# A change to a kernel

A Trainium2 kernel in raw Bass. Each change is traced through the code before it is run; then its result is given, and at the end why.

## The inputs

From the reference program:

~~~python
D_MODEL = 1024
BATCH = 1
SEQ = 256
DEPTH = 1
RET_HEADS = 8
RET_DK = 64
RET_DV = 128
RET_CHUNK = 128
ROPE_BASE = 10000.0
SB_HEADS = 8
SB_DH = 64
SB_BLOCK = 128
PEER_HEADS = 8
N_KEYS = 128
N_EXPERTS = N_KEYS * N_KEYS
PEER_TOPK = 16
PEER_DKEY = 256
PEER_CHUNK = 128
EPS = 1e-6
RET_QK = RET_HEADS * RET_DK
RET_V = RET_HEADS * RET_DV
SB_W = SB_HEADS * SB_DH
IN_SIZES = (RET_QK, RET_QK, RET_V, RET_V, SB_W, SB_W, SB_W, D_MODEL, D_MODEL)
IN_WIDTH = sum(IN_SIZES)
DEPTH_2 = 2
CHUNK = 64
N_MIXERS = 2
N_A_LAYERS = (DEPTH_2 + 1) // 2
N_B_LAYERS = DEPTH_2 // 2
SGU_CHUNK = 2 * CHUNK
SGU_HALF = D_MODEL
SGU_GROUPS = 16
SGU_GROUP_DIM = SGU_HALF // SGU_GROUPS
RWKV_HEAD_DIM = 64
RWKV_HEADS = D_MODEL // RWKV_HEAD_DIM
DECAY_LORA = 64
AAA_LORA = 64
GATE_LORA = 160
GN_EPS = 64e-5
N_SHIFT_MIX = 6
FFN_DIM = 2816
CONV_WIDTH = 3
RMS_EPS = 1e-6
_drawn_inputs = setup_inputs
def setup_inputs(seed=0):
    out = dict(first_inputs(seed))
    for name, value in second_inputs(seed + 1).items():
        if name != "x":
            out[name + "_2"] = value
    return out
def setup_inputs(seed=0):
    import zlib
    import numpy as np
    out = dict(_drawn_inputs(seed))
    spreads = {}
    factors = {'ret_k_norm': 2.995,
     'ret_group_norm': 2.78,
     'sb_q_norm': 3.978,
     'sb_k_norm': 4.257,
     'sgu_b_in_2': 3.666,
     'sgu_g_v_2': 5.213,
     'rwkv_w1_2': 8.0,
     'rwkv_w2_2': 8.0,
     'rwkv_a0_2': 3.331,
     'rwkv_a1_2': 8.0,
     'rwkv_a2_2': 8.0,
     'rwkv_k_k_2': 3.266,
     'rwkv_ln_w_2': 3.01,
     'rwkv_ln_b_2': 7.784,
     'ffn_conv_b_2': 3.216}
    for name, (base, spread) in spreads.items():
        noise = np.random.default_rng([zlib.crc32(name.encode()), seed]).standard_normal(out[name].shape)
        drawn = base * np.exp(spread * noise) if base else spread * noise
        out[name] = __import__('jax').numpy.asarray(drawn.astype(out[name].dtype))
    for name, factor in factors.items():
        out[name] = (out[name] * factor).astype(out[name].dtype)
    return out
~~~

## The kernel

This version passes the check below. Parts that the changes do not touch are left out, as marked.

~~~python
import numpy as np
import concourse.bass as bass
from concourse import mybir
P = 128
D = 1024
KT = D // P
SEQ = 256
TC = SEQ // P
HEADS = 8
DK = 64
DV = 128
N_KEYS = 128
TOPK = 16
SLOTS = HEADS * TOPK
# ... lines 15 to 19 left out
EPS = 1e-6
GN_EPS = 64e-5
MASKED = -30000.0
# ... lines 23 to 28 stand in the diff
AX = mybir.AxisListType.X
RQ, RK, RV, SQ, SK, SV, RG, GA, GB = 0, 512, 1024, 2048, 2560, 3072, 3584, 4608, 5632
PROJ_W = 6656
CONST_PARTS = [("ident", 128), ("decay", HEADS * 256), ("cos", 64), ("sin", 64), ("stick_neg", 128),
# ... lines 33 to 35 left out
CONST_AT = {}
_at = 0
for _n, _w in CONST_PARTS:
    CONST_AT[_n] = (_at, _w)
    _at += _w
CONST_W = _at
# ... lines 42 to 47 left out
for _n, _w in PARAM_PARTS:
    PARAM_AT[_n] = _at
    _at += _w
# ... lines 51 to 56 stand in the diff
L_BSB = L_BRET + N_BRET
L_WOUT = L_BSB + N_BSB
L_WQ = L_WOUT + N_WOUT
L_PEER_END = L_WQ + N_WQ
L_SIN = L_PEER_END
L_WS = L_SIN + 4
L_SOUT = L_WS + 1
L_SGU_END = L_SOUT + 2
# ... lines 65 to 73 left out
        self.uses = [0] * 8
        self.at = {}
        self.next = 0
    def take(self, name):
        b = self.next
        self.next = (b + 1) % 8
        self.at[name] = (b, self.uses[b])
# ... lines 81 to 88 left out
    def sync(self):
        self.eng.wait_ge(self.sem, self.n)
# ... lines 91 to 93 left out
def build(nc, d_x, d_const, d_param, d_rows, d_ring, d_k12, d_u, d_v, d_up, d_down, d_brow, d_final, d_out, upto=99):
    plan = BankPlan()
    sems = {}
    def S(name):
        if name not in sems:
            sems[name] = nc.alloc_semaphore(name)
        return sems[name]
    base = (nc.sbuf_base + 31) // 32 * 32
    total = (nc.sbuf_base + nc.sbuf_bytes_remaining - base) // 4
    def view(name, at, shape, dt=F32):
        return nc.alloc_sbuf_tensor_at(name, [P] + list(shape), dt, offset=base + 4 * at)
    at = 0
# ... lines 106 to 113 left out
    const = keep("const", [CONST_W])
    param = keep("param", [PARAM_W])
    k12 = keep("k12", [2, 128])
    X = keep("X", [TC, D])
    XN = keep("XN", [TC, D])
# ... lines 119 to 124 stand in the diff
    at += 1536
    RING_AT = at
    ring = view("ring", RING_AT, [RING, SLOT_W])
    ARENA_AT = RING_AT + RING * SLOT_W
    BROW_W = 3072
    BROW_AT = total - BROW_W
    ARENA_W = BROW_AT - ARENA_AT
    DECAY_AT = CONST_AT["decay"][0]
    def C(name):
        a, w = CONST_AT[name]
        return const[:, a:a + w]
# ... lines 136 to 140 left out
    cos, sin = (C(n).rearrange("p (c f) -> p c f", c=TC) for n in ("cos", "sin"))
# ... lines 142 to 151 left out
    assert a <= total, (a, BROW_AT, ARENA_W, RING_AT, total)
    SP = view("SP", XN_AT, [4, 384])
    retT = view("retT", XT_AT, [HEADS, SEQ])
    mixT = view("mixT", XN_AT, [KT, SEQ])
    Y = proj[:, :, RQ:RQ + 1024]
    scr = proj[:, :, SQ:SQ + 1024]
# ... lines 158 to 169 stand in the diff
    top_i = view("top_i", a, [TC, 16, TOPK], U32)
    a += 512
    top_if = view("top_if", a, [TC, 16, TOPK])
    a += 512
    best = view("best", a, [TC, HEADS, TOPK])
    a += 256
    pos = view("pos", a, [TC, SLOTS], U32)
    a += 256
    pos12 = view("pos12", a, [2, TC, SLOTS], U32)
    a += 512
    pos12f = view("pos12f", a, [2, TC, SLOTS])
# ... lines 181 to 197 stand in the diff
    b_s = view("b_s", BROW_AT + 2048, [8, P])
    uT = view("uT", ARENA_AT, [KT, SEQ])
    vv = view("vv", ARENA_AT + 2048, [TC, D])
    yT = view("yT", ARENA_AT + 4096, [KT, SEQ])
    sq_junk = view("sq_junk", ARENA_AT + 6144, [TC, D])
# ... lines 203 to 227 left out
        view(n, kslot[i], [PAIRS, P]) for i, n in enumerate(("m_xd", "m_yd", "m_ex", "m_x2", "m_y2", "m_x4", "m_y4", "m_r")))
    ak, rb, rk_, btok, ktok = (
        view(n, w, [PAIRS, P]) for n, w in (("ak", XT_AT), ("rb", XT_AT + 1024), ("rk_", XN_AT), ("btok", XN_AT + 1024),
                                            ("ktok", ARENA_AT + 2048 * 5 + 1024)))
# ... lines 232 to 239 left out
    PS = [nc.alloc_psum_tensor(f"bank{b}", [P, 512], F32) for b in range(8)]
    filled = [S(f"bank{b}_filled") for b in range(8)]
    drained = [S(f"bank{b}_drained") for b in range(8)]
    ring_loaded = [S(f"ring{i}_loaded") for i in range(RING)]
    release = {}
    def wait_filled(eng, name):
        b, k = plan.at[name]
        eng.wait_ge(filled[b], k + 1)
        return PS[b]
    def wait_drained(eng, name):
        b, k = plan.at[name]
        eng.wait_ge(drained[b], k + 1)
    def drain(name, ins):
        ins.then_inc(drained[plan.at[name][0]], 1)
    def wait_x(eng, i):
        if i == 0:
            for c in range(TC):
                eng.wait_ge(S(f"x{c}_loaded"), 16)
# ... lines 258 to 265 left out
        else:
            eng.wait_ge(S("experts_added" if i == 2 else "ffn_added"), 4)
    def bc(ap, shape):
        return ap.to_broadcast([P] + list(shape))
    with nc.Block() as block:
        @block.tensor
        def _(pe):
# ... lines 273 to 405 left out
            for c in range(TC):
                for g in range(4):
                    o = fill(("ps", c, g))
                    for j in range(4):
# ... lines 410 to 469 stand in the diff
            pe.wait_ge(S("experts_added"), 4)
            for j in range(2):
                cols("su", L_SIN + j, j, XT)
            for j in range(2):
                rows("sv", L_SIN + 2 + j, j, XT)
# ... lines 475 to 490 left out
            def feed_forward(l):
                transposes_of_norm(3 + 2 * l)
                for b in range(8):
                    pe.wait_ge(drained[b], plan.uses[b])
# ... lines 495 to 497 left out
                def up(n, s, loaded, reuse):
                    if reuse is not None:
                        pe.wait_ge(S("up_used"), reuse)
                    pe.wait_ge(S(f"up{s}_loaded"), loaded)
# ... lines 502 to 508 left out
                def down(n, s, loaded, last=False):
                    pe.wait_ge(S("hT_ready"), n + 1 + base_)
                    pe.wait_ge(S(f"down{s}_loaded"), loaded)
# ... lines 512 to 690 left out
        def _(sp):
            def load(n):
# ... lines 693 to 696 left out
                sp.dma_start(ring[:, n % RING, :], d_ring[n]).then_inc(ring_loaded[n % RING], 16)
            for c in range(TC):
                sp.dma_start(X[:, c, :], d_x[c * P:(c + 1) * P, :]).then_inc(S(f"x{c}_loaded"), 16)
            sp.dma_start(const[:, :], d_const).then_inc(S("const_loaded"), 16)
            sp.dma_start(param[:, :], d_param).then_inc(S("param_loaded"), 16)
            sp.dma_start(qk_gain[:, :, :], d_rows).then_inc(S("gain_loaded"), 16)
            sp.dma_start(k12[:, :, :], d_k12).then_inc(S("k12_loaded"), 16)
# ... lines 704 to 736 stand in the diff
                        load(n)
            def feed_loads(l):
                def pair(n, s, free):
                    if free is not None:
                        sp.wait_ge(S("up_filled"), free)
                    sp.dma_start(ring[:, s, :], d_up[l][n]).then_inc(S(f"up{s}_loaded"), 16)
                    if free is not None:
                        sp.wait_ge(S("hT_used"), free)
                    sp.dma_start(ring[:, 2 + s, 0:2048], d_down[l][n]).then_inc(S(f"down{s}_loaded"), 16)
# ... lines 746 to 755 left out
            if upto >= 7:
                sp.wait_ge(S("up_filled"), FBLOCKS)
                sp.wait_ge(S("hT_used"), FBLOCKS)
                for n in range(L_R, L_END):
                    if n < L_R + RING:
                        sp.dma_start(ring[:, n % RING, :], d_ring[n]).then_inc(ring_loaded[n % RING], 16)
# ... lines 762 to 779 left out
            else:
                wait_x(sp, {1: 0, 2: 1, 3: 1, 4: 2, 5: 3, 6: 4, 7: 5}[upto])
                for c in range(TC):
                    sp.wait_ge(S(f"x{c}_loaded"), 16)
# ... lines 784 to 786 left out
        def _(act):
            A = nc.scalar.activation
            step = Steps(act, S("act_steps"))
            def norm_sums(i):
                wait_x(act, i)
                for c in range(TC):
                    A(XN[:, c, :], X[:, c, :], ACT.Square, accum_out=stat[:, 2 * i + c:2 * i + c + 1]).then_inc(S("norm_ss"), 1)
                act.wait_ge(S("norm_ms"), i + 1)
                A(stat[:, 16 + 2 * i:18 + 2 * i], stat[:, 16 + 2 * i:18 + 2 * i], ACT.Sqrt).then_inc(S("norm_sd"), 1)
            def norm_turned(i, gain):
                for b in (1, 3):
                    o = wait_filled(act, ("xt", i, b))
                    for m in range(2):
                        t = A(XT[:, 2 * b + m, :], o[:, m * SEQ:(m + 1) * SEQ], ACT.Copy, scale=col(gain, 2 * b + m))
                    drain(("xt", i, b), t)
            def copy(name, dst):
                o = wait_filled(act, name)
                drain(name, A(dst, o[:, :], ACT.Copy))
# ... lines 805 to 807 left out
            if upto >= 2:
                for s in range(4):
                    act.wait_ge(S("qk_ms"), s + 1)
                    A(stat[:, 128 + 16 * s:144 + 16 * s], stat[:, 128 + 16 * s:144 + 16 * s], ACT.Sqrt).then_inc(S("qk_sd"), 1)
            for j in range(7, 13):
                for c in range(TC):
                    o = wait_filled(act, ("proj", j, c))
                    drain(("proj", j, c), A(proj[:, c, j * 512:(j + 1) * 512], o[:, :], ACT.Silu if j < 9 else ACT.Sigmoid))
# ... lines 816 to 820 left out
            for h in range(HEADS):
                o = wait_filled(act, ("ry", h))
                drain(("ry", h), A(Y[:, :, h * DV:(h + 1) * DV], o[:, 0:256].rearrange("p (c e) -> p c e", c=TC), ACT.Copy))
            act.wait_ge(S("ret_ms"), 1)
            A(stat[:, 416:432], stat[:, 416:432], ACT.Sqrt).then_inc(S("ret_sd"), 1)
            for half in range(2):
                act.wait_ge(S("minus_abs_ready"), half + 1)
                step(A(SP[:, :, :], SP[:, :, :], ACT.Exp))
                A(SP[:, :, :], SP[:, :, :], ACT.Ln, bias=C("ones")[:, 0:1]).then_inc(S("ln_ready"), 1)
# ... lines 830 to 832 left out
                A(W[:, :, :], Z[:, :, :], ACT.Exp).then_inc(S("stick_w_ready"), 1)
            for b in (1, 3):
                o = wait_filled(act, ("rt", b))
                for m in range(2):
                    t = A(retT[:, 2 * b + m, :], o[:, m * SEQ:(m + 1) * SEQ], ACT.Copy, scale=col("ret_group_norm", 2 * b + m))
                drain(("rt", b), t)
            for b in (1, 3):
                copy(("mt", b), mixT[:, 2 * b:2 * b + 2, :])
            if upto < 3:
# ... lines 842 to 876 stand in the diff
            norm_turned(2, "norm_mix0")
            for b in range(4):
                o = wait_filled(act, ("su", b))
                for m in range(2):
                    t = A(uT[:, 2 * b + m, :], o[:, m * SEQ:(m + 1) * SEQ], ACT.Gelu, bias=col("b_u", 2 * b + m))
                drain(("su", b), t)
# ... lines 883 to 887 left out
            for c in range(TC):
                A(sq_junk[:, c, :], vv[:, c, :], ACT.Square, accum_out=stat[:, 432 + c:433 + c]).then_inc(S("vv_ss"), 1)
            act.wait_ge(S("vv_ms"), 1)
            A(stat[:, 434:436], stat[:, 434:436], ACT.Sqrt).then_inc(S("vv_sd"), 1)
            if upto < 6:
                return
            def feed_forward(l):
# ... lines 895 to 898 left out
                def block_(n, s, first):
# ... lines 900 to 902 left out
                    for j in range(4):
                        z = PS[2 * s + j // 2][:, (j % 2) * SEQ:(j % 2 + 1) * SEQ]
                        tap = lambda k: param[:, bass.ds(n * 16 + (at_ + 4 * j + k), 1)]
                        A(acc[:, s, j, :], z, ACT.Identity, scale=tap(2), bias=tap(3)).then_inc(S("tap2_ready"), 1)
                    act.wait_ge(S("gate_conv"), n + (base_ + 1))
                    A(gate[:, s, :, :], acc[:, s, 0:2, :], ACT.Silu).then_inc(S("silu_ready"), 1)
# ... lines 909 to 926 left out
            drain(("lw",), A(lora[0:64, 0, :], o[0:64, 0:SEQ], ACT.Tanh))
            o = wait_filled(act, ("la",))
            drain(("la",), A(lora[0:64, 1, :], o[0:64, 0:SEQ], ACT.Copy))
            o = wait_filled(act, ("lg",))
            A(lora[:, 2, :], o[:, 0:SEQ], ACT.Sigmoid)
            drain(("lg",), A(lora[0:32, 3, :], o[0:32, SEQ:2 * SEQ], ACT.Sigmoid))
            for name, dst, bias in (("w2", sgT, "w0"), ("a2", aaT, "a0")):
                for b in range(4):
# ... lines 935 to 937 left out
                    drain((name, b), t)
# ... lines 939 to 942 left out
            A(ssT[:, :, :], ssT[:, :, :], ACT.Sqrt).then_inc(S("kk_sd"), 1)
            act.wait_ge(S("cl_ready"), 1)
            A(decT[:, :, :], clT[:, :, :], ACT.Exp).then_inc(S("exp_ready"), 1)
            A(incT[:, :, :], clT[:, :, :], ACT.Exp, scale=-1.0).then_inc(S("exp_ready"), 1)
            act.wait_ge(S("cl_before_ready"), 1)
            A(sgT[:, :, :], sgT[:, :, :], ACT.Exp).then_inc(S("exp_ready"), 1)
# ... lines 949 to 967 left out
        def _(ve):
            V = nc.vector
            step = Steps(ve, S("dve_steps"))
# ... lines 971 to 1036 left out
            for h in range(HEADS):
# ... lines 1038 to 1041 left out
                drain(("rs", h), V.tensor_tensor(PT[:, h % 2, SEQ:384], o[:, SEQ:384], decay[:, h, 0:P], ALU.mult))
# ... lines 1043 to 1053 left out
            V.tensor_scalar(stat[:, 416:432], stat[:, 400:416], 1.0 / DV, EPS, ALU.mult, ALU.add).then_inc(S("ret_ms"), 1)
# ... lines 1055 to 1061 left out
            for half in range(2):
                if half:
                    ve.wait_ge(S("stick_w_ready"), half)
                for h in range(4):
# ... lines 1066 to 1069 left out
                    drain(("zs", 4 * half + h), V.tensor_scalar(Z[:, h, P:2 * P], o[:, P:2 * P], DK ** -0.5, None, ALU.mult))
# ... lines 1071 to 1075 left out
                for h in range(4):
                    o = wait_filled(ve, ("cum", 4 * half + h))
                    drain(("cum", 4 * half + h), V.tensor_tensor(Z[:, h, :], Z[:, h, :], o[:, 0:384], ALU.subtract))
                wait_drained(ve, ("cum", 4 * half + 3))
                V.tensor_copy(stat[:, 480:481], C("ones")[:, 0:1]).then_inc(S("stick_log_ready"), 1)
                o = wait_filled(ve, ("sb", half))
                drain(("sb", half), V.tensor_copy(sbT[:, 2 * half:2 * half + 2, :], o[:, :].rearrange("p (m t) -> p m t", m=2)))
            for b in (0, 2):
# ... lines 1084 to 1086 left out
                drain(("rt", b), t)
# ... lines 1088 to 1090 left out
            for j in range(2):
                for c in range(TC):
                    o = wait_filled(ve, ("ya", j, c))
                    drain(("ya", j, c), V.tensor_tensor(Y[:, c, j * 512:(j + 1) * 512], o[:, :], proj[:, c, GA + j * 512:GA + (j + 1) * 512], ALU.mult))
            for j in range(2):
                for c in range(TC):
                    o = wait_filled(ve, ("yb", j, c))
                    t_ = tmp[:, c, j * 512:(j + 1) * 512]
                    drain(("yb", j, c), V.tensor_tensor(t_, o[:, :], proj[:, c, GB + j * 512:GB + (j + 1) * 512], ALU.mult))
# ... lines 1100 to 1103 left out
                copy(("mt", b), mixT[:, 2 * b:2 * b + 2, :].rearrange("p m t -> p (m t)"))
            add_to_x("wo")
            if upto < 3:
# ... lines 1107 to 1112 stand in the diff
                for m in range(n):
                    step.mark(V.max(val(m)[:, 0:8], src(m)))
                step.sync()
# ... lines 1116 to 1125 left out
                    step.mark(V.max_index(idx(m)[:, 8:16], val(m)[:, 8:16], src(m)))
                step.sync()
            for c in range(TC):
# ... lines 1129 to 1134 stand in the diff
                                     bc(v4[:, :, 1, :].unsqueeze(2), [HEADS, TOPK, TOPK]), ALU.add))
                flat = lambda h: cand[:, c, h, :, :].rearrange("p a b -> p (a b)")
                top16(HEADS, flat, lambda h: best[:, c, h, :], lambda h: pos[:, c, h * TOPK:(h + 1) * TOPK])
                step.mark(V.tensor_scalar(pos12[:, 0, c, :], pos[:, c, :], 4, None, ALU.logical_shift_right))
                step(V.tensor_scalar(pos12[:, 1, c, :], pos[:, c, :], TOPK - 1, None, ALU.bitwise_and))
                g4 = pick[:, 2, c, :].rearrange("p (h k) -> p h k", h=HEADS)
                V.tensor_tensor(g4, best[:, c, :, :], bc(best[:, c, :, 0:1], [HEADS, TOPK]), ALU.subtract).then_inc(S("margin_ready"), 1)
                step(V.tensor_copy(pos12f[:, :, c, :], pos12[:, :, c, :]))
                i4 = top_if[:, c, :, :].rearrange("p (h j) k -> p h j k", j=2)
                for j in range(2):
                    step.mark(V.tensor_tensor(oh[:, j, :, :], bc(pos12f[:, j, c, :].unsqueeze(2), [SLOTS, TOPK]),
                                              bc(C("iota")[:, 0:TOPK].unsqueeze(1), [SLOTS, TOPK]), ALU.is_equal))
                step.sync()
                for j in range(2):
                    o4 = oh[:, j, :, :].rearrange("p (h k) a -> p h k a", h=HEADS)
                    step.mark(V.tensor_tensor(o4, o4, bc(i4[:, :, j, :].unsqueeze(2), [HEADS, TOPK, TOPK]), ALU.mult))
# ... lines 1151 to 1195 stand in the diff
            norm_turned(2, "norm_mix0")
            ve.wait_ge(S("b_v_loaded"), 16)
            ve.wait_ge(S("b_s_loaded"), 16)
            for j in range(2):
                for c in range(TC):
                    o = wait_filled(ve, ("sv", j, c))
                    drain(("sv", j, c), V.tensor_tensor(vv[:, c, j * 512:(j + 1) * 512], o[:, :], b_v[:, j * 512:(j + 1) * 512], ALU.add))
            ve.wait_ge(ring_loaded[L_WS % RING], 16 * (L_WS // RING + 1))
            V.tensor_tensor(ws[:, :, :], ring[:, L_WS % RING, 0:2048].rearrange("p (g t) -> p g t", g=16), bc(C("up_to").unsqueeze(1), [16, P]), ALU.mult).then_inc(S("ws_ready"), 1)
            ve.wait_ge(S("vv_ss"), 2)
            V.tensor_scalar(stat[:, 434:436], stat[:, 432:434], 1.0 / D, EPS, ALU.mult, ALU.add).then_inc(S("vv_ms"), 1)
            ve.wait_ge(S("vv_sd"), 1)
            step(V.reciprocal(stat[:, 436:438], stat[:, 434:436]))
            for c in range(TC):
                V.tensor_scalar(vv[:, c, :], vv[:, c, :], stat[:, 436 + c:437 + c], None, ALU.mult).then_inc(S("vv_ready"), 1)
            for b in range(4):
                wait_drained(ve, ("su", b))
            for b in range(4):
# ... lines 1214 to 1218 left out
                drain(("sp", b), t)
# ... lines 1220 to 1260 left out
            for b in range(4):
                wait_drained(ve, ("xt", 4, b))
            step.mark(V.tensor_tensor(XX[:, :, 1:SEQ], XT[:, :, 0:SEQ - 1], XT[:, :, 1:SEQ], ALU.subtract))
            step(V.tensor_scalar(XX[:, :, 0:1], XT[:, :, 0:1], -1.0, None, ALU.mult))
            for n, (mu, after) in enumerate(((0, None), (2, None), (3, ("r", 3)), (1, ("k", 3)), (4, ("v", 1, 1)), (5, ("lw",)))):
                if after:
                    wait_filled(ve, after)
                for k in range(KT):
                    V.scalar_tensor_tensor(MX[n % 2][:, k, :], XX[:, k, :], col("mu", 8 * mu + k), XT[:, k, :], ALU.mult, ALU.add).then_inc(S("mix_ready"), 1)
# ... lines 1270 to 1314 left out
            for c in range(NRC):
# ... lines 1316 to 1336 left out
                def half_copy(b, name, dst):
                    o = wait_filled(ve, (name, c, b))
                    drain((name, c, b), V.tensor_copy(dst[:, 4 * b:4 * b + 4, :], quad(o)))
# ... lines 1340 to 1368 left out
                drain(("rhs", c), V.tensor_copy(rhs8[:, :, :], eight(o)))
                o = wait_filled(ve, ("u", c))
                drain(("u", c), V.tensor_copy(u8[:, :, :], eight(o)))
                wait_filled(ve, ("y_", c))
                o = wait_filled(ve, ("ds", c))
                drain(("ds", c), V.tensor_tensor(st8[:, :, :], eight(o), st8[:, :, :], ALU.add))
                wait_drained(ve, ("ds", c))
# ... lines 1376 to 1388 left out
            V.tensor_scalar(stat[:, 128:160], stat[:, 96:128], 1.0 / DK, GN_EPS, ALU.mult, ALU.add).then_inc(S("ys_ms"), 1)
# ... lines 1390 to 1401 left out
            for p in range(PAIRS):
# ... lines 1403 to 1408 left out
                drain(("yt", p), t)
# ... lines 1410 to 1415 left out
            ve.wait_ge(S("xn_ready"), 14)
            for c in range(TC):
# ... lines 1418 to 1423 stand in the diff
            nc.gpsimd.memset(starts[:, :], 1.0).then_inc(S("starts_ones"), 1)
            g.wait_ge(S("starts_ones"), 1)
# ... lines 1426 to 1431 left out
def _constants():
    out = np.zeros((P, CONST_W), np.float32)
    def put(name, a):
        at, w = CONST_AT[name]
# ... lines 1436 to 1460 left out
def _layout(inputs):
# ... lines 1462 to 1470 left out
    at = 0
# ... lines 1472 to 1482 left out
    ring = np.concatenate([
# ... lines 1484 to 1491 left out
    params += [column(f[f"rwkv_{n}_2"][0].reshape(-1)) for n in ("w0", "a0", "k_k", "k_a", "r_k")]
    for l in range(2):
        taps = np.concatenate([f["ffn_conv_w_2"][l], f["ffn_conv_b_2"][l][None]])
        params.append(taps.reshape(4, 2, FBLOCKS, 2, P).transpose(4, 2, 1, 3, 0).reshape(P, 176))
    params = np.concatenate(params, axis=1)
# ... lines 1497 to 1504 stand in the diff
    parity = lambda a: np.repeat(a, DK, axis=0)
    ln = [parity(f[f"rwkv_ln_{n}_2"][0].reshape(PAIRS, 2, DK).transpose(1, 0, 2).reshape(2, -1)) for n in "wb"]
    bs = parity(f["sgu_b_s_2"][0].reshape(8, 2, P).transpose(1, 0, 2).reshape(2, -1))
    brow = np.concatenate([wide(f["sgu_b_in_2"][0][D:]), ln[0], ln[1], bs], axis=1)
# ... lines 1509 to 1514 left out
def _program(nc, arrays, upto=99):
# ... lines 1516 to 1526 left out
~~~

## The check

Each version is built for the chip and then run in the instruction-level simulator with its race detector on. The run must end, and the outputs must be finite and agree with the reference within bounds. A version can fail by a data race, a semaphore race, a deadlock, NaN or inf, wrong values, a read of memory that it has not written, or a refusal by the build. The simulator fills memory that was never written with NaN and refuses most reads of bytes that still belong to an earlier tile. The race detector takes semaphore waits and drains, with what follows from them, as order. Queue order serves between TensorE's matmuls and transposes, except in the row-tile case below; on another engine it does not order a compute instruction's write after an earlier compute instruction's read, whatever the distance. It also counts as data races, when nothing orders them, two engines on one PSUM bank and 32-partition quadrant, reads included; two matmuls from different row tiles of one tiling mode into one bank and quadrant; and two Pool instructions in which different Q7 cores both read or both write the same 16 partitions, the cores being counted from each operand's start partition. A wait on an engine's compute instruction covers its earlier compute instructions. Most reads of SBUF or PSUM bytes last written under another tensor's name are refused, padding included.

## Change 1, to the kernel above

~~~diff
--- before.py
+++ after.py
@@ -23,6 +23,7 @@
 KNOCKED_OUT = -3.0e38
 DECAY_SCALE = -0.6065306597126334
 F32 = mybir.dt.float32
+F32R = mybir.dt.float32r
 U32 = mybir.dt.uint32
 ALU = mybir.AluOpType
 ACT = mybir.ActivationFunctionType
@@ -51,6 +52,7 @@
 PARAM_W = _at
 RING = 4
 SLOT_W = 4096
+ROWS_RING = 8
 N_WIN, N_BRET, N_BSB, N_WOUT, N_WQ = 13, 2, 1, 2, 4
 L_WIN = 0
 L_BRET = L_WIN + N_WIN
@@ -119,6 +121,7 @@
     XN_AT = at - TC * D
     XT = keep("XT", [KT, SEQ])
     XT_AT = at - KT * SEQ
+    QK_GAIN_AT = at
     qk_gain = keep("qk_gain", [4, DK])
     stat = keep("stat", [512])
     EXTRA_AT = at
@@ -158,12 +161,11 @@
     sbT = proj[:, 0, SQ:SQ + 1024].rearrange("p (m t) -> p m t", m=4)
     a = ARENA_AT
     qT = view("qT", a, [16, SEQ])
+    oh = view("oh", a, [2, SLOTS, TOPK])
     a += 4096
     sc = view("sc", a, [TC, 16, N_KEYS])
     a += 4096
     cand = view("cand", a, [TC, HEADS, TOPK, TOPK])
-    a += 4096
-    oh = view("oh", a, [2, SLOTS, TOPK])
     a += 4096
     top_v = view("top_v", a, [TC, 16, TOPK])
     a += 512
@@ -181,17 +183,27 @@
     a += 512
     pick = view("pick", a, [3, TC, SLOTS])
     a += 768
-    assert a <= BROW_AT, (a, BROW_AT, ARENA_W, RING_AT, total)
-    pickT = view("pickT", XN_AT, [3, SEQ])
-    gates = view("gates", RING_AT, [N_KEYS, SEQ])
+    HALF_TILES = N_KEYS // 2
+    EXP_ROUND, PICK_ROUND = 6, 7
+    table = view("table", RING_AT, [N_KEYS, SEQ])
     U_AT = RING_AT + N_KEYS * SEQ
-    u_ring = view("u_ring", U_AT, [2, 2, D])
-    onehot2 = view("onehot2", U_AT + 4096, [2, 4, N_KEYS])
-    onehot1 = view("onehot1", U_AT + 4096 + 1024, [2, 4, N_KEYS])
-    v_slots = [view("v_slot0", U_AT + 4096, [2, D])[:, :, :], const[:, DECAY_AT:DECAY_AT + 2048].rearrange("p (j n) -> p j n", j=2)]
-    assert U_AT + 4096 + 2048 <= total
-    act_h = view("act_h", EXTRA_AT, [2, SEQ])
-    aT = view("aT", EXTRA_AT + 512, [2, SEQ])
+    assert RING_AT + HALF_TILES * SEQ == ARENA_AT and a <= U_AT
+    rows_at = [U_AT + D * i for i in range(ROWS_RING - 1)] + [EXTRA_AT]
+    assert U_AT + D * (ROWS_RING - 1) <= total
+    rows_raw = [view(f"rows_raw{i}", w, [D]) for i, w in enumerate(rows_at)]
+    rows_lo = [view(f"rows_lo{i}", w, [D], F32R) for i, w in enumerate(rows_at)]
+    rows_hi = [view(f"rows_hi{i}", XT_AT + D * i, [D], F32R) for i in range(2)]
+    rows_hi_f = [t[:, :].bitcast(F32) for t in rows_hi]
+    x_hi = view("x_hi", XN_AT, [KT, SEQ], F32R)
+    x_hi_f = x_hi[:, :, :].bitcast(F32)
+    x_lo = view("x_lo", DECAY_AT, [KT, SEQ], F32R)
+    pickT = [view("keys1T", EXTRA_AT + D, [SEQ]), view("keys2T", EXTRA_AT + D + SEQ, [SEQ]), view("weightT", QK_GAIN_AT, [SEQ])]
+    keys2 = stat[:, 448:456].rearrange("p (s q) -> p s q", s=2)
+    onehot2 = view("onehot2", XN_AT, [2, 4, N_KEYS])
+    onehot1 = view("onehot1", XN_AT + 1024, [2, 4, N_KEYS])
+    a_hi = [view(f"a_hi{i}", XN_AT + SEQ * i, [SEQ], F32R) for i in range(2)]
+    a_hi_f = [t[:, :].bitcast(F32) for t in a_hi]
+    a_lo = [view(f"a_lo{i}", XN_AT + 512 + SEQ * i, [SEQ], F32R) for i in range(2)]
     b_v = view("b_v", BROW_AT, [D])
     ln_w = view("ln_w", BROW_AT + 1024, [PAIRS, DK])
     ln_b = view("ln_b", BROW_AT + 1536, [PAIRS, DK])
@@ -410,60 +422,77 @@
                         m = 4 * g + j
                         t = mm(o[:, j * P:(j + 1) * P], qT[:, m, c * P:(c + 1) * P], k12[:, m % 2, :], start=True, stop=True)
                     full(("ps", c, g), t)
+            for b in range(8):
+                used = plan.uses[b]
+                pe.wait_ge(drained[b], used)
+            pe.wait_ge(S("x_lo_ready"), 1)
+            def hidden(t, q, first):
+                o = PS[q % 4][:, 0:SEQ]
+                if not (first and q < 4):
+                    pe.wait_ge(S("hidden_used"), t - 3)
+                pe.wait_ge(S("u_hi_ready"), t + 1)
+                hi, lo = (w.rearrange("p (k e) -> p k e", k=KT) for w in (rows_hi[q % 2][:, :], rows_lo[q][:, :]))
+                for k in range(KT):
+                    mm(o, hi[:, k, :], x_hi[:, k, :], start=k == 0, stop=False)
+                    mm(o, hi[:, k, :], x_lo[:, k, :], start=False, stop=False)
+                pe.wait_ge(S("u_lo_ready"), t + 1)
+                for k in range(KT):
+                    m = mm(o, lo[:, k, :], x_hi[:, k, :], start=False, stop=k == KT - 1)
+                m.then_inc(S("hidden_filled"), 1)
+            def hidden_round(i, first=False):
+                for q in range(ROWS_RING):
+                    hidden(i * ROWS_RING + q, q, first)
+            hidden_round(0, True)
+            with pe.Fori(1, PICK_ROUND) as i:
+                hidden_round(i)
+            plan.next = 4
             for c in range(TC):
                 pe.wait_ge(S("pick_ready"), c + 1)
                 o = fill(("pk", c))
                 for j in range(3):
                     t = nc.tensor.transpose(o[:, j * P:(j + 1) * P], pick[:, j, c, :], ident)
                 full(("pk", c), t)
-            for b in range(8):
-                used = plan.uses[b]
-                pe.wait_ge(drained[b], used)
+            with pe.Fori(PICK_ROUND, N_KEYS // ROWS_RING) as i:
+                hidden_round(i)
             def gate_group(s, ready):
-                pe.wait_ge(S("onehot_ready"), ready)
+                pe.wait_ge(S("onehot1_ready"), ready)
+                pe.wait_ge(S("onehot2_ready"), ready)
                 for q in range(4):
                     t = mm(PS[s][:, q * P:(q + 1) * P], onehot2[:, s, q, :], onehot1[:, s, q, :], start=True, stop=True)
                 t.then_inc(S("gates_filled"), 1)
+            pe.wait_ge(S("hidden_used"), N_KEYS)
             gate_group(0, 1)
             gate_group(1, 2)
             with pe.Fori(1, SEQ // 8) as i:
                 for s in range(2):
-                    pe.wait_ge(S("gates_copied"), i * 2 + s - 1)
+                    pe.wait_ge(S("gates_applied"), i * 2 + s - 1)
                     gate_group(s, i * 2 + s + 1)
-            pe.wait_ge(S("gates_copied"), SEQ // 4)
+            for c in range(TC):
+                wait_drained(pe, ("pk", c))
             if upto < 4:
                 return
-            for b in range(4):
-                mm(PS[4 + b][:, :], C("zeros"), const[:, CONST_AT["cos"][0]:CONST_AT["cos"][0] + 512], start=True, stop=False, skip_group_check=True)
-            def hidden(t, q, loaded):
-                if loaded is not None:
-                    pe.wait_ge(S(f"u{q // 2}_loaded"), loaded)
-                u = u_ring[:, q // 2, q % 2, :].rearrange("p (k e) -> p k e", k=KT)
-                for k in range(KT):
-                    m = mm(PS[q % 2][:, 0:SEQ], u[:, k, :], XT[:, k, :], start=k == 0, stop=k == KT - 1)
-                m.then_inc(S("hidden_filled"), 1)
-            def output(t, q, loaded, last=False):
-                pe.wait_ge(S("aT_ready"), t + 1)
-                if loaded is not None:
-                    pe.wait_ge(S(f"v{q // 2}_loaded"), loaded)
-                for c in range(TC):
-                    for h in range(2):
-                        m = mm(PS[4 + 2 * c + h][:, :], aT[:, q % 2, c * P:(c + 1) * P], v_slots[q // 2][:, q % 2, h * 512:(h + 1) * 512],
-                               start=False, stop=last, skip_group_check=True)
-                m.then_inc(S("aT_used"), 1)
-            def four(i, first):
-                for q in range(4):
-                    if not (first and q < 2):
-                        pe.wait_ge(S("hidden_used"), i * 4 + q - 1)
-                    hidden(i * 4 + q, q, i * 16 + 16 if q % 2 == 0 else None)
-                    if q:
-                        output(i * 4 + q - 1, q - 1, i * 16 + 16 if (q - 1) % 2 == 0 else None)
-                    elif not first:
-                        output(i * 4 - 1, 3, None)
-            four(0, True)
-            with pe.Fori(1, N_KEYS // 4) as i:
-                four(i, False)
-            output(N_KEYS - 1, 3, None, last=True)
+            def output(t, q, first=False, last=False):
+                banks = [(c, h, PS[4 + 2 * c + h][:, :]) for c in range(TC) for h in range(2)]
+                rows_of = lambda w, h: w[:, h * 512:(h + 1) * 512]
+                tokens = lambda w, c: w[:, c * P:(c + 1) * P]
+                pe.wait_ge(S("v_hi_ready"), t + 1)
+                pe.wait_ge(S("a_hi_ready"), t + 1)
+                for c, h, o in banks:
+                    mm(o, tokens(a_hi[q % 2], c), rows_of(rows_hi[q % 2], h), start=first, stop=False, skip_group_check=True)
+                pe.wait_ge(S("a_lo_ready"), t + 1)
+                for c, h, o in banks:
+                    mm(o, tokens(a_lo[q % 2], c), rows_of(rows_hi[q % 2], h), start=False, stop=False, skip_group_check=True)
+                pe.wait_ge(S("v_lo_ready"), t + 1)
+                for c, h, o in banks:
+                    m = mm(o, tokens(a_hi[q % 2], c), rows_of(rows_lo[q], h), start=False, stop=last, skip_group_check=True)
+                m.then_inc(S("rows_used"), 1)
+            for q in range(ROWS_RING):
+                output(q, q, first=q == 0)
+            with pe.Fori(1, N_KEYS // ROWS_RING - 1) as i:
+                for q in range(ROWS_RING):
+                    output(i * ROWS_RING + q, q)
+            for q in range(ROWS_RING):
+                output(N_KEYS - ROWS_RING + q, q, last=q == ROWS_RING - 1)
             if upto < 5:
                 return
             transposes_of_norm(2)
@@ -704,33 +733,40 @@
             last = {1: L_BRET, 2: L_WQ, 3: L_PEER_END, 4: L_PEER_END}.get(upto, L_PEER_END)
             for n in range(last):
                 load(n)
+            if upto >= 3:
+                for j in range(N_WOUT):
+                    for c in range(TC):
+                        wait_filled(sp, ("wo", j, c))
+                for q in range(ROWS_RING):
+                    sp.dma_start(rows_raw[q][:, :], d_u[q]).then_inc(S(f"u{q}_loaded"), 16)
+                with sp.Fori(1, N_KEYS // ROWS_RING) as i:
+                    for q in range(ROWS_RING):
+                        sp.wait_ge(S("hidden_filled"), i * ROWS_RING + (q + 1 - ROWS_RING))
+                        sp.dma_start(rows_raw[q][:, :], d_u[i * ROWS_RING + q]).then_inc(S(f"u{q}_loaded"), 16)
             if upto >= 4:
-                for c in range(TC):
-                    wait_drained(sp, ("pk", c))
-                def expert(m, s, free):
-                    if free is not None:
-                        sp.wait_ge(S("hidden_filled"), free)
-                    sp.dma_start(u_ring[:, s, :, :], d_u[m]).then_inc(S(f"u{s}_loaded"), 16)
-                    if free is not None:
-                        sp.wait_ge(S("aT_used"), free)
-                    sp.dma_start(v_slots[s], d_v[m]).then_inc(S(f"v{s}_loaded"), 16)
-                sp.wait_ge(S("gates_filled"), SEQ // 4)
-                expert(0, 0, None)
-                expert(1, 1, None)
-                with sp.Fori(1, N_KEYS // 4) as i:
-                    expert(i * 2, 0, i * 4 - 2)
-                    expert(i * 2 + 1, 1, i * 4)
+                for q in range(ROWS_RING):
+                    sp.wait_ge(S("hidden_filled"), N_KEYS - ROWS_RING + q + 1)
+                    sp.dma_start(rows_raw[q][:, :], d_v[q]).then_inc(S(f"v{q}_loaded"), 16)
+                def v_rounds(start, stop):
+                    with sp.Fori(start, stop) as i:
+                        for q in range(ROWS_RING):
+                            sp.wait_ge(S("rows_used"), i * ROWS_RING + (q + 1 - ROWS_RING))
+                            sp.dma_start(rows_raw[q][:, :], d_v[i * ROWS_RING + q]).then_inc(S(f"v{q}_loaded"), 16)
+                v_rounds(1, HALF_TILES // ROWS_RING + 2)
             if upto >= 5:
-                sp.wait_ge(S("aT_ready"), N_KEYS)
-                sp.wait_ge(S("aT_used"), N_KEYS)
+                sp.wait_ge(S("rows_used"), HALF_TILES)
+                for n in range(L_SIN, L_SIN + RING):
+                    sp.dma_start(ring[:, n % RING, :], d_ring[n]).then_inc(ring_loaded[n % RING], 16)
+            if upto >= 4:
+                v_rounds(HALF_TILES // ROWS_RING + 2, N_KEYS // ROWS_RING)
+            if upto >= 5:
+                sp.wait_ge(S("rows_used"), N_KEYS)
                 sp.dma_start(b_v[:, :], d_brow[:, 0:1024]).then_inc(S("b_v_loaded"), 16)
                 sp.dma_start(b_s[:, :, :], d_brow[:, 2048:3072].rearrange("p (m t) -> p m t", m=8)).then_inc(S("b_s_loaded"), 16)
                 sp.dma_start(ln_w[:, :, :], d_brow[:, 1024:1536].rearrange("p (m v) -> p m v", m=8)).then_inc(S("ln_loaded"), 16)
                 sp.dma_start(ln_b[:, :, :], d_brow[:, 1536:2048].rearrange("p (m v) -> p m v", m=8)).then_inc(S("ln_loaded"), 16)
-                for n in range(L_SIN, L_SGU_END):
-                    if n < L_SIN + RING:
-                        sp.dma_start(ring[:, n % RING, :], d_ring[n]).then_inc(ring_loaded[n % RING], 16)
-                    elif release.get(n - RING) is None:
+                for n in range(L_SIN + RING, L_SGU_END):
+                    if release.get(n - RING) is None:
                         sp.wait_ge(S("ws_ready"), 1)
                         sp.dma_start(ring[:, n % RING, :], d_ring[n]).then_inc(ring_loaded[n % RING], 16)
                     else:
@@ -842,35 +878,68 @@
                 return
             norm_sums(1)
             norm_turned(1, "norm_ffn")
+            for b in range(4):
+                wait_drained(act, ("xt", 1, b))
+            A(x_hi[:, :, :], XT[:, :, :], ACT.Copy).then_inc(S("x_hi_ready"), 1)
             for b in range(1, 8, 2):
                 copy(("pq", b), qT[:, 2 * b:2 * b + 2, :])
             for c in range(TC):
                 for g in range(4):
                     copy(("ps", c, g), sc[:, c, 4 * g:4 * g + 4, :])
+            act.wait_ge(S("x_lo_ready"), 1)
+            def hidden_gelu(t, q):
+                act.wait_ge(S("hidden_filled"), t + 1)
+                A(table[:, t, :], PS[q % 4][:, 0:SEQ], ACT.Gelu_apprx_tanh).then_inc(S("hidden_used"), 1)
+            def hidden_round(i, first=False):
+                for q in range(ROWS_RING):
+                    t = i * ROWS_RING + q
+                    early = first and q < 2
+                    if not early:
+                        act.wait_ge(S("hidden_filled"), t - 1)
+                    act.wait_ge(S(f"u{q}_loaded"), i * 16 + 16)
+                    A(rows_hi[q % 2][:, :], rows_raw[q][:, :], ACT.Copy).then_inc(S("u_hi_ready"), 1)
+                    if not early:
+                        hidden_gelu(t - 2, (q - 2) % ROWS_RING)
+            hidden_round(0, True)
+            with act.Fori(1, EXP_ROUND) as i:
+                hidden_round(i)
             for c in range(TC):
                 act.wait_ge(S("margin_ready"), c + 1)
                 A(pick[:, 2, c, :], pick[:, 2, c, :], ACT.Exp).then_inc(S("margin_exp"), 1)
+            with act.Fori(EXP_ROUND, HALF_TILES // ROWS_RING) as i:
+                hidden_round(i)
             for c in range(TC):
                 o = wait_filled(act, ("pk", c))
-                drain(("pk", c), A(pickT[:, :, c * P:(c + 1) * P], o[:, 0:384].rearrange("p (j t) -> p j t", j=3), ACT.Copy))
-            def gate_copy(n, s, first):
-                act.wait_ge(S("gates_filled"), n + 1)
-                A(gates[:, :, bass.ds(n * 4, 4)], PS[s][:, :].rearrange("p (q n) -> p n q", q=4), ACT.Copy).then_inc(S("gates_copied"), 1)
-            with act.Fori(0, SEQ // 8) as i:
+                for j in range(3):
+                    t = A(pickT[j][:, c * P:(c + 1) * P], o[:, j * P:(j + 1) * P], ACT.Copy)
+                drain(("pk", c), t)
+            with act.Fori(HALF_TILES // ROWS_RING, N_KEYS // ROWS_RING) as i:
+                hidden_round(i)
+            for t in (N_KEYS - 2, N_KEYS - 1):
+                hidden_gelu(t, t % ROWS_RING)
+            def keys_of_group(n, s):
+                A(keys2[:, s, :], pickT[1][:, bass.ds(n * 4, 4)], ACT.Copy).then_inc(S("keys2_ready"), 1)
+            for s in range(2):
+                keys_of_group(s, s)
+            with act.Fori(1, SEQ // 8) as i:
                 for s in range(2):
-                    gate_copy(i * 2 + s, s, False)
+                    act.wait_ge(S("onehot2_ready"), i * 2 + (s - 1))
+                    keys_of_group(i * 2 + s, s)
             if upto < 4:
                 return
-            def expert_gelu(t, s, first):
-                act.wait_ge(S("hidden_filled"), t + 1)
-                if not first:
-                    act.wait_ge(S("aT_ready"), t - 1)
-                A(act_h[:, s, :], PS[s][:, 0:SEQ], ACT.Gelu_apprx_tanh).then_inc(S("hidden_used"), 1)
-            expert_gelu(0, 0, True)
-            expert_gelu(1, 1, True)
-            with act.Fori(1, N_KEYS // 2) as i:
-                for s in range(2):
-                    expert_gelu(i * 2 + s, s, False)
+            def output_round(i, first=False):
+                for q in range(ROWS_RING):
+                    t = i * ROWS_RING + q
+                    act.wait_ge(S(f"v{q}_loaded"), i * 16 + 16)
+                    if not (first and q < 2):
+                        act.wait_ge(S("rows_used"), t - 1)
+                    A(rows_hi[q % 2][:, :], rows_raw[q][:, :], ACT.Copy).then_inc(S("v_hi_ready"), 1)
+                    if first and q == 0:
+                        act.wait_ge(S("gates_applied"), SEQ // 4)
+                    A(a_hi[q % 2][:, :], table[:, t, :], ACT.Copy).then_inc(S("a_hi_ready"), 1)
+            output_round(0, True)
+            with act.Fori(1, N_KEYS // ROWS_RING) as i:
+                output_round(i)
             if upto < 5:
                 return
             norm_sums(2)
@@ -1107,6 +1176,8 @@
                 return
             norm_rows(1)
             norm_turned(1, "norm_ffn")
+            ve.wait_ge(S("x_hi_ready"), 1)
+            V.tensor_tensor(x_lo[:, :, :], XT[:, :, :], x_hi_f, ALU.subtract).then_inc(S("x_lo_ready"), 1)
             for b in range(0, 8, 2):
                 copy(("pq", b), qT[:, 2 * b:2 * b + 2, :].rearrange("p m t -> p (m t)"))
             def top16(n, src, val, idx):
@@ -1129,6 +1200,8 @@
                 for g in range(4):
                     wait_drained(ve, ("ps", c, g))
                 top16(16, lambda m: sc[:, c, m, :], lambda m: top_v[:, c, m, :], lambda m: top_i[:, c, m, :])
+                if c:
+                    step.sync()
                 step.mark(V.tensor_copy(top_if[:, c, :, :], top_i[:, c, :, :]))
                 v4 = top_v[:, c, :, :].rearrange("p (h j) k -> p h j k", j=2)
                 step(V.tensor_tensor(cand[:, c, :, :, :], bc(v4[:, :, 0, :].unsqueeze(3), [HEADS, TOPK, TOPK]),
@@ -1151,45 +1224,47 @@
                 step.sync()
                 for j in range(2):
                     step.mark(V.tensor_reduce(pick[:, j, c, :], oh[:, j, :, :], AX, ALU.add))
+                step.sync()
+            for c in range(TC):
+                g4 = pick[:, 2, c, :].rearrange("p (h k) -> p h k", h=HEADS)
                 ve.wait_ge(S("margin_exp"), c + 1)
                 step(V.tensor_reduce(stat[:, 448:456], g4, AX, ALU.add))
                 step(V.reciprocal(stat[:, 464:472], stat[:, 448:456]))
                 V.tensor_tensor(g4, g4, bc(stat[:, 464:472].unsqueeze(2), [HEADS, TOPK]), ALU.mult).then_inc(S("pick_ready"), 1)
             for c in range(TC):
                 wait_drained(ve, ("pk", c))
-            def one_hots(n, s, first):
-                if not first:
-                    ve.wait_ge(S("gates_filled"), n - 1)
+            ve.wait_ge(S("hidden_filled"), N_KEYS)
+            def weighted_rows(n, s):
                 for q in range(4):
-                    of = lambda j: pickT[:, j, bass.ds(n * 4 + q, 1)]
-                    V.tensor_scalar(onehot2[:, s, q, :], C("iota"), of(1), None, ALU.is_equal)
+                    of = lambda j: pickT[j][:, bass.ds(n * 4 + q, 1)]
                     t = V.tensor_scalar(onehot1[:, s, q, :], C("iota"), of(0), of(2), ALU.is_equal, ALU.mult)
-                t.then_inc(S("onehot_ready"), 1)
-            one_hots(0, 0, True)
-            one_hots(1, 1, True)
-            with ve.Fori(1, SEQ // 8) as i:
+                t.then_inc(S("onehot1_ready"), 1)
+            def apply_gates(n, s):
+                ve.wait_ge(S("gates_filled"), n + 1)
+                h = table[:, :, bass.ds(n * 4, 4)]
+                V.tensor_tensor(h, PS[s][:, :].rearrange("p (q n) -> p n q", q=4), h, ALU.mult).then_inc(S("gates_applied"), 1)
+            for s in range(2):
+                weighted_rows(s, s)
+            ve.wait_ge(S("hidden_used"), N_KEYS)
+            with ve.Fori(0, SEQ // 8 - 1) as i:
                 for s in range(2):
-                    one_hots(i * 2 + s, s, False)
+                    apply_gates(i * 2 + s, s)
+                    weighted_rows(i * 2 + (s + 2), s)
+            for s in range(2):
+                apply_gates(SEQ // 4 - 2 + s, s)
             if upto < 4:
                 return
-            def gated(t, s, first):
-                ve.wait_ge(S("hidden_used"), t + 1)
-                if not first:
-                    ve.wait_ge(S("aT_used"), t - 1)
-                V.tensor_tensor(aT[:, s, :], act_h[:, s, :], gates[:, t, :], ALU.mult).then_inc(S("aT_ready"), 1)
-            ve.wait_ge(S("gates_copied"), SEQ // 4)
-            gated(0, 0, True)
-            gated(1, 1, True)
-            with ve.Fori(1, N_KEYS // 2) as i:
-                for s in range(2):
-                    gated(i * 2 + s, s, False)
+            with ve.Fori(0, N_KEYS // ROWS_RING) as i:
+                for q in range(ROWS_RING):
+                    ve.wait_ge(S("v_hi_ready"), i * ROWS_RING + (q + 1))
+                    V.tensor_tensor(rows_lo[q][:, :], rows_raw[q][:, :], rows_hi_f[q % 2], ALU.subtract).then_inc(S("v_lo_ready"), 1)
             def add_open_banks(sem, ready, count):
                 ve.wait_ge(S(ready), count)
                 for c in range(TC):
                     for h in range(2):
                         x = X[:, c, h * 512:(h + 1) * 512]
                         V.tensor_tensor(x, PS[4 + 2 * c + h][:, :], x, ALU.add).then_inc(S(sem), 1)
-            add_open_banks("experts_added", "aT_used", N_KEYS)
+            add_open_banks("experts_added", "rows_used", N_KEYS)
             if upto < 5:
                 return
             norm_rows(2)
@@ -1418,6 +1493,33 @@
                 V.tensor_tensor(XN[:, c, :], XN[:, c, :], g_final[:, :], ALU.mult).then_inc(S("out_ready"), 1)
         @block.gpsimd
         def _(g):
+            if upto < 3:
+                return
+            with g.Fori(0, N_KEYS // ROWS_RING) as i:
+                for q in range(ROWS_RING):
+                    g.wait_ge(S("u_hi_ready"), i * ROWS_RING + (q + 1))
+                    nc.gpsimd.tensor_tensor(rows_lo[q][:, :], rows_raw[q][:, :], rows_hi_f[q % 2], ALU.subtract).then_inc(S("u_lo_ready"), 1)
+            for c in range(TC):
+                wait_drained(g, ("pk", c))
+            g.wait_ge(S("hidden_filled"), N_KEYS)
+            def rows_of_keys2(n, s):
+                g.wait_ge(S("keys2_ready"), n + 1)
+                for q in range(4):
+                    t = nc.gpsimd.tensor_scalar(onehot2[:, s, q, :], C("iota"), keys2[:, s, q:q + 1], None, ALU.is_equal)
+                t.then_inc(S("onehot2_ready"), 1)
+            for s in range(2):
+                rows_of_keys2(s, s)
+            with g.Fori(1, SEQ // 8) as i:
+                for s in range(2):
+                    g.wait_ge(S("gates_filled"), i * 2 + (s - 1))
+                    rows_of_keys2(i * 2 + s, s)
+            if upto < 4:
+                return
+            with g.Fori(0, N_KEYS // ROWS_RING) as i:
+                for q in range(ROWS_RING):
+                    t = i * ROWS_RING + q
+                    g.wait_ge(S("a_hi_ready"), i * ROWS_RING + (q + 1))
+                    nc.gpsimd.tensor_tensor(a_lo[q % 2][:, :], table[:, t, :], a_hi_f[q % 2], ALU.subtract).then_inc(S("a_lo_ready"), 1)
             if upto < 7:
                 return
             g.wait_ge(S("vst_loaded"), 16 * 8)
@@ -1497,8 +1599,8 @@
     assert params.shape == (P, PARAM_W)
     rows = np.stack([f[n][0] for n in ("ret_q_norm", "ret_k_norm", "sb_q_norm", "sb_k_norm")])
     k12 = np.stack([f["peer_sub_keys_1"][0].T, f["peer_sub_keys_2"][0].T], axis=1)
-    u = f["peer_u"][0].reshape(N_KEYS // 2, 2, N_KEYS, KT, P).transpose(0, 4, 1, 3, 2).reshape(N_KEYS // 2, P, 2, D)
-    v = f["peer_v"][0].reshape(N_KEYS // 2, 2, N_KEYS, D).transpose(0, 2, 1, 3)
+    u = f["peer_u"][0].reshape(N_KEYS, N_KEYS, KT, P).transpose(0, 3, 2, 1).reshape(N_KEYS, P, D)
+    v = f["peer_v"][0].reshape(N_KEYS, N_KEYS, D)
     up = f["ffn_w_up_2"].reshape(2, KT, P, 2, FBLOCKS, 256).transpose(0, 4, 2, 3, 1, 5).reshape(2, FBLOCKS, P, SLOT_W)
     down = f["ffn_w_down_2"].reshape(2, FBLOCKS, 2, P, D).transpose(0, 1, 3, 2, 4).reshape(2, FBLOCKS, P, 2 * D)
     wide = lambda a: np.broadcast_to(a.reshape(1, -1), (P, a.size))
~~~

### Trace

1. Hunks in order.
- Constants: `F32R`, `ROWS_RING = 8`, `QK_GAIN_AT`.
- Views: `oh` now aliases `qT`. `table` replaces `gates` at `RING_AT`. `rows_raw`/`rows_lo` share eight slots (seven at `U_AT`, one at `EXTRA_AT`). `rows_hi` lies on XT, `x_hi` on XN, `x_lo` on the decay constants. `pickT` is three tensors, `keys2` is `stat[:, 448:456]`, and `onehot*`, `a_hi`, `a_lo` lie on XN.
- PE: `hidden` on banks 0-3, `pk` on banks 4 and 5, gate groups on banks 0 and 1, `output` on banks 4-7.
- SP: u loads, then v loads, through `rows_raw`; SGU ring loads move earlier.
- ACT: hi copies, gelu into `table`, `keys2` copies, `a_hi`.
- DVE: `x_lo`, two added syncs, normalisation in its own loop, `weighted_rows`, `apply_gates`, v lo.
- Pool: u lo, `onehot2`, `a_lo`.
- Layout: u and v as one expert row per tile.

2. Space. `RING_AT + 64*256 == ARENA_AT` holds, since 4*4096 = 16384. The arena ends at 3*4096 + 4*512 + 2*256 + 512 + 768 = 15872 words if the unseen increment is 512, under 16384. The old code asserted `U_AT + 6144 <= total`; the new one needs `U_AT + 7168`. `CONST_W` and `PARAM_W` are left out, so the total cannot be formed. `EXTRA_AT` holds 1024 + 256 + 256 = 1536 words, equal to `at += 1536`.

3. Are float32r operands legal? The DMAs write `rows_raw` as F32, so no cast arises on SP. ACT, DVE and Pool write the F32R tensors, and the hi ones are read back through `bitcast(F32)` under the same name. Pool touches only SBUF. The Trainium skill does not say whether Pool may write float32r. `apply_gates` has one PSUM input.

4. First u loads. SP waits for `("wo", j, c)` filled, then writes `U_AT` onward, which is `ARENA_AT + 16384` and inside the old `proj` (13312 words plus what follows). The wo matmuls follow `mixT`, which follows the DVE reads of GA and GB. Slot 7 at `EXTRA_AT` may be `Z` or `W`, whose uses precede `sb` on PE; those lines are left out.

5. `x_hi` over XN. ACT waits for `("xt", 1, b)` drained for b = 0..3, so the transposes have read XN and XT is complete. `x_lo` over decay follows `x_hi_ready`, which comes after the wo and norm chain. `rows_hi` overwrites XT. ACT waits for `x_lo_ready`, which covers the DVE read, and its `pq` and `ps` copies follow the PE reads of XT. The ACT read of XT for `x_hi` is covered through `x_lo_ready`.

6. Hidden loop.
- t=0: ACT waits `u0_loaded` 16 and writes `rows_hi[0]`. Pool waits `u_hi_ready` 1 and writes `rows_lo[0]` over the raw bytes. PE uses bank 0.
- t=2: ACT waits `hidden_filled` 1, so PE has finished t=0, and PE itself waited `u_lo_ready` 1. `rows_hi[0]` is free.
- t=8: SP waits `hidden_filled` 8+1-8 = 1 before reloading slot 0.
- PE t=4 waits `hidden_used` 1, the gelu of t=0 on bank 0, which ACT issues at its trip 2.
- Last: gelu 126 and 127 come after the loop, giving 128 increments.

7. Does `table` overwrite live data? Rows 0..63 lie on the ring, last read by the `pq` matmuls, earlier on PE. Rows from 64 lie on the arena. ACT runs rounds up to 7, whose gelus reach t=61, then drains `pk`. That needs `pick_ready` 2, which covers the earlier DVE work on `sc`, `cand` and `oh`. `pick` is read by the transposes before the fill. This is closed.

8. Can it deadlock around `pk`? PE stops after t=55 for `pick_ready`, which needs `margin_exp`, issued by ACT after trip 47. Trip 47 needs `hidden_filled` 46, which is available. The `pk` fills on banks 4 and 5 need no drain from ACT, as all banks were drained earlier. PE t=56..61 need `hidden_used` up to 58, and ACT trip 63 needs `hidden_filled` 62, which is t=61. All are met.

9. `oh` over `qT`. For c=0 DVE has waited only `("ps", 0, g)` drained, for g = 0..3. The matmuls `("ps", 1, g)` read `qT[:, m, 128:256]`. DVE then writes `oh[:, j, :, :]` in the c=0 trip, covering all 4096 words of `qT`. Does any wait order that write after those reads? Between the waits and the `oh` write stand `top16`, `step` syncs on `dve_steps`, and copies; all are DVE-only waits.

The drain of `("ps", 0, 3)` is incremented by an ACT copy that waited for PE's fill of `("ps", 0, 3)`. That covers PE only up to the last c=0 matmul. The wait on `margin_exp` came after the `oh` write in the old code and is now later still. The `("ps", 1, g)` matmuls are issued after that point, and no edge returns from them to DVE until `wait_drained(ve, ("ps", 1, g))` in the c=1 trip.

Before the change `oh` had its own 4096 words. Now the DVE write and the PE reads touch the same bytes with no semaphore between them. In time PE finishes long before, because two `top16` passes intervene, so values and tensor names would come out right. Between two engines the detector counts only waits and drains, with what follows from them, as order, so this is a write after read across engines that nothing orders. The printed lines of this loop show no closing wait.

10. DVE loop otherwise. `if c: step.sync()` and the new sync after the reduces order the reuse of `oh` for c=1. In the normalisation loop, the c=1 reduce writes `stat[448:456]` after a synced reciprocal. The c=1 reciprocal rewrites `stat[464:472]`, which the c=0 multiply read. The synced reduce between them covers that multiply.

11. `keys2` on `stat[448:456]`. ACT writes it after `pk` filled, which follows `pick_ready` 2. It reads `pickT[1]`, which ACT wrote itself. PE has no wait on that drain before the gates end, and the intervening ACT waits are on `hidden_filled` and `u*_loaded`. Those chains pass through later ACT instructions: `u_hi_ready` for t=64 onward covers the earlier copies, so it closes. `weightT` over `qk_gain` is long dead.

12. Gates. Pool and DVE wait `hidden_filled` 128 before writing over `x_hi`. Group n=2: DVE waits `gates_filled` 1 in `apply_gates(0)` before rewriting `onehot1[0]`. Pool waits `gates_filled` 1, ACT waits `onehot2_ready` 1 before rewriting `keys2[0]`, and PE waits `gates_applied` 1. The counts reach 64.

13. Output. `a_hi` over `onehot2` waits `gates_applied` 64. ACT's first `rows_hi` write follows gelu 127. For t≥2 `rows_used` t-1 frees `rows_hi`, `a_hi` and, through `a_hi_ready`, `a_lo`. The early ring loads wait `rows_used` 64, which covers reads of table rows 0..63. Each of banks 4-7 gets `start` once. The arithmetic drops only the lo×lo term.

14. Weighing. The printed waits close every place but step 9, where `oh` overwrites `qT` while the c=1 score matmuls are unordered against it on every schedule. A build refusal over space or float32r on Pool would come earlier but is not shown by the printed lines. The forecast is a data race on the `qT`/`oh` bytes.

Verdict before the run: it fails with a data race (chance of passing: 17 in 100).

### Result

The version failed with a data race.

~~~text
RaceCondition: Single-core race (core 0)
WRITE(oh_68) without proper synchronization with prior op READ(qT_67) which is PE instruction #625, but this WRITE is only synchronized with PE instructions through #624.
Prior Instruction I-971 :  PE Matmult wait:S[bank4_drained]>=13 out=[dt.float32@bank4_set:[[512, 128], [1, 128]]] in=[dt.float32@k12_51_set:[[256, 128], [1, 128]], dt.float32@qT_67_set+128:[[4096, 128], [1, 128]]] start_tensor_calc=True stop_tensor_calc=True tile_size=(128, 128) tile_position=(0, 0) 
Current Instruction I-6937 : DVE TensorTensor wait:S[dve_steps]>=178 out=[dt.float32@oh_68_set:[[4096, 128], [1, 2048]]] in=[dt.float32@pos12f_77_set:[[512, 128], [1, 128], [0, 16]], dt.float32@const_49_set+3584:[[3840, 128], [0, 128], [1, 16]]] op=AluOpType.is_equal  update:S[dve_steps]++1
~~~

## Trying a fix

Step 9 found it: DVE's `oh` write I-6937, still in the `c=0` trip, overtakes no wait on PE matmul #625, which reads `qT` from word 128, so belongs to `("ps", 1, 0)`. DVE's knowledge ends at #624. Waiting for the last score fill supplies the missing order.

~~~diff
--- before.py
+++ after.py
@@ -1214,4 +1214,5 @@
                 V.tensor_tensor(g4, best[:, c, :, :], bc(best[:, c, :, 0:1], [HEADS, TOPK]), ALU.subtract).then_inc(S("margin_ready"), 1)
                 step(V.tensor_copy(pos12f[:, :, c, :], pos12[:, :, c, :]))
+                wait_filled(ve, ("ps", TC - 1, 3))
                 i4 = top_if[:, c, :, :].rearrange("p (h j) k -> p h j k", j=2)
                 for j in range(2):
~~~

The fill of `("ps", 1, 3)` ends every matmul that reads `qT`, and PE order covers the earlier ones. It needs only ACT's `ps` copies, which come before ACT waits for `margin_ready`, so no cycle arises. No count or space changes. The remaining risk is a later fault that the early stop hid, in the output stage or after it; the printed waits there appear closed. Chance of passing: 82 in 100.

The patched version passed the check.

The run confirms that the wait closes the race and that no later fault shows in the simulator; the patched version was not run on a chip. It cures the fault and keeps the change, giving up only an overlap of the `c=1` score matmuls with the `c=0` one-hot work. It could also stand just before the DVE trips. "It needs only ACT's `ps` copies" is false: those matmuls need the `pq` copies of ACT and DVE into `qT`, all earlier.

## Why change 1 failed

The deciding rule is the check's: semaphore waits and drains, with what follows from them, count as order, and `oh` had 4096 words of its own before the change. The Trainium skill (Trainium Architecture — The Big Picture) says that engines synchronize only through semaphores, so the hazard is real on a chip.

The trace in hindsight. Step 9 decided it and holds. Step 2 has two slips: its terms sum to 16128 words, not 15872, which is still under 16384, and the increment it calls unseen is printed in the diff as `a += 512` before `pick`. The runs settle the build questions of steps 2 and 3: the space and the Pool writes of float32r were accepted. The patched version adds one wait, so no second fault appeared in the simulator. Steps 2 and 4 rested on left-out lines (the sizes behind `CONST_W` and `PARAM_W`, the earlier contents of `EXTRA_AT`), and step 4 guessed `Z` or `W`. Step 4 also put `U_AT` inside the old `proj` without support: the start of `proj` is not printed, and if it starts at `ARENA_AT`, its 13312 words end before `ARENA_AT + 16384`. Step 8 relied on the unprinted `fill`. Step 11 closed ACT's own read of `pickT[1]` loosely: `u_hi_ready` covers the copies, and the order returns to ACT through Pool or PE and `hidden_filled`. Step 9's remark on timing was not tested.

To carry over. When a view is moved onto the bytes of another tensor, find the last accesses to the old bytes on every engine and check that semaphore waits or drains, with what follows from them, order each of these before the new writes to the same bytes. A wait for the results of chunk c need not cover the readers of later chunks, while the write may span bytes that those chunks still read.
